# Start-up reordering: load order, per-tile release of the split input, and the input norm's sum of squares shared between the GPSIMD and Vector engines

A Trainium2 kernel in raw Bass, reviewed for correctness before it was run.

## The reference

~~~python
import math
import jax, jax.numpy as jnp
from jax import lax
import numpy as np
D_MODEL = 2048
BATCH = 1
SEQ = 256
DEPTH = 1
CHUNK = 64
Q_BLOCK = 128
MLA_HEADS = 8
MLA_Q_LORA = 512
MLA_KV_LORA = 256
MLA_NOPE = 128
MLA_ROPE = 64
MLA_V = 128
ROPE_THETA = 10000.0
FOX_HEADS = 8
FOX_HEAD_DIM = 128
D_FF = 4 * D_MODEL
EPS = 1e-6
OFF_CQ = 0
OFF_CKV = OFF_CQ + MLA_Q_LORA
OFF_KR = OFF_CKV + MLA_KV_LORA
OFF_FQ = OFF_KR + MLA_ROPE
OFF_FK = OFF_FQ + FOX_HEADS * FOX_HEAD_DIM
OFF_FV = OFF_FK + FOX_HEADS * FOX_HEAD_DIM
OFF_FF = OFF_FV + FOX_HEADS * FOX_HEAD_DIM
OFF_G = OFF_FF + FOX_HEADS
D_IN = OFF_G + 2 * D_MODEL
kernel_name = "hybrid_mla_fox_gated_block"
def rmsnorm(x, g):
    xf = x.astype(jnp.float32)
    y = xf * lax.rsqrt(jnp.mean(xf * xf, axis=-1, keepdims=True) + EPS)
    return (y * g.astype(jnp.float32)).astype(x.dtype)
def rope_tables(seq_len):
    pos = jnp.arange(seq_len, dtype=jnp.float32)
    inv = 1.0 / (ROPE_THETA ** (jnp.arange(0, MLA_ROPE, 2, dtype=jnp.float32) / MLA_ROPE))
    ang = pos[:, None] * inv[None, :]
    return jnp.cos(ang), jnp.sin(ang)
def apply_rope(x, cos, sin):
    half = x.shape[-1] // 2
    x1, x2 = x[..., :half], x[..., half:]
    c = cos.astype(x.dtype)
    s = sin.astype(x.dtype)
    return jnp.concatenate([x1 * c - x2 * s, x1 * s + x2 * c], axis=-1)
def block_attention(q, k, v, scale, chunk_causal, cum=None):
    B, H, S, Dq = q.shape
    Dv = v.shape[-1]
    nb = S // Q_BLOCK
    qb = q.reshape(B, H, nb, Q_BLOCK, Dq).transpose(2, 0, 1, 3, 4)
    k_pos = jnp.arange(S)
    xs = (jnp.arange(nb), qb)
    if cum is not None:
        cb = cum.reshape(B, H, nb, Q_BLOCK).transpose(2, 0, 1, 3)
        xs = xs + (cb,)
    def one_block(args):
        i, q_blk = args[0], args[1]
        s = jnp.einsum('bhqd,bhkd->bhqk', q_blk, k,
                       preferred_element_type=jnp.float32) * scale
        q_pos = i * Q_BLOCK + jnp.arange(Q_BLOCK)
        if chunk_causal:
            mask = (k_pos // CHUNK)[None, :] <= (q_pos // CHUNK)[:, None]
        else:
            mask = k_pos[None, :] <= q_pos[:, None]
        if cum is not None:
            c_blk = args[2]
            s = s + c_blk[..., :, None] - cum[:, :, None, :]
        s = jnp.where(mask, s, -jnp.inf)
        p = jax.nn.softmax(s, axis=-1)
        return jnp.einsum('bhqk,bhkd->bhqd', p.astype(v.dtype), v)
    out = lax.map(one_block, xs)
    return out.transpose(1, 2, 0, 3, 4).reshape(B, H, S, Dv)
def mla_branch(proj, q_norm, w_uq, kv_norm, w_ukv, cos, sin):
    B, S, _ = proj.shape
    cq = rmsnorm(proj[..., OFF_CQ:OFF_CKV], q_norm)
    q = (cq @ w_uq).reshape(B, S, MLA_HEADS, MLA_NOPE + MLA_ROPE).transpose(0, 2, 1, 3)
    ckv = rmsnorm(proj[..., OFF_CKV:OFF_KR], kv_norm)
    kv = (ckv @ w_ukv).reshape(B, S, MLA_HEADS, MLA_NOPE + MLA_V).transpose(0, 2, 1, 3)
    k_nope, v = kv[..., :MLA_NOPE], kv[..., MLA_NOPE:]
    k_rope = apply_rope(proj[:, None, :, OFF_KR:OFF_FQ], cos, sin)
    q = jnp.concatenate([q[..., :MLA_NOPE], apply_rope(q[..., MLA_NOPE:], cos, sin)], axis=-1)
    k = jnp.concatenate(
        [k_nope, jnp.broadcast_to(k_rope, (B, MLA_HEADS, S, MLA_ROPE))], axis=-1)
    o = block_attention(q, k, v, 1.0 / math.sqrt(MLA_NOPE + MLA_ROPE), chunk_causal=True)
    return o.transpose(0, 2, 1, 3).reshape(B, S, MLA_HEADS * MLA_V)
def fox_branch(proj, f_bias):
    B, S, _ = proj.shape
    def heads(a):
        return a.reshape(B, S, FOX_HEADS, FOX_HEAD_DIM).transpose(0, 2, 1, 3)
    q = heads(proj[..., OFF_FQ:OFF_FK])
    k = heads(proj[..., OFF_FK:OFF_FV])
    v = heads(proj[..., OFF_FV:OFF_FF])
    logf = jax.nn.log_sigmoid((proj[..., OFF_FF:OFF_G] + f_bias).astype(jnp.float32))
    cum = jnp.cumsum(logf, axis=1).transpose(0, 2, 1)
    o = block_attention(q, k, v, 1.0 / math.sqrt(FOX_HEAD_DIM), chunk_causal=False, cum=cum)
    return o.transpose(0, 2, 1, 3).reshape(B, S, FOX_HEADS * FOX_HEAD_DIM)
def setup_inputs(seed: int = 0) -> dict:
    key = jax.random.key(seed)
    ks = jax.random.split(key, 20)
    f32 = jnp.float32
    def w(k, shape, fan_in):
        return jax.random.normal(k, shape, f32) * (fan_in ** -0.5)
    def gain(k, shape):
        return 1.0 + 0.02 * jax.random.normal(k, shape, f32)
    return {
        "x": jax.random.normal(ks[0], (BATCH, SEQ, D_MODEL), f32),
        "attn_norm": gain(ks[1], (DEPTH, D_MODEL)),
        "w_in": w(ks[2], (DEPTH, D_MODEL, D_IN), D_MODEL),
        "fox_f_bias": jax.random.uniform(ks[3], (DEPTH, FOX_HEADS), f32, 1.0, 6.0),
        "q_norm": gain(ks[4], (DEPTH, MLA_Q_LORA)),
        "w_uq": w(ks[5], (DEPTH, MLA_Q_LORA, MLA_HEADS * (MLA_NOPE + MLA_ROPE)), MLA_Q_LORA),
        "kv_norm": gain(ks[6], (DEPTH, MLA_KV_LORA)),
        "w_ukv": w(ks[7], (DEPTH, MLA_KV_LORA, MLA_HEADS * (MLA_NOPE + MLA_V)), MLA_KV_LORA),
        "w_mla_branch": w(ks[8], (DEPTH, MLA_HEADS * MLA_V, D_MODEL), MLA_HEADS * MLA_V),
        "w_fox_branch": w(ks[9], (DEPTH, FOX_HEADS * FOX_HEAD_DIM, D_MODEL), FOX_HEADS * FOX_HEAD_DIM),
        "w_out": w(ks[10], (DEPTH, D_MODEL, D_MODEL), D_MODEL),
        "mlp_norm": gain(ks[11], (DEPTH, D_MODEL)),
        "w_up": w(ks[12], (DEPTH, D_MODEL, D_FF), D_MODEL),
        "w_down": w(ks[13], (DEPTH, D_FF, D_MODEL), D_FF),
        "final_norm": gain(ks[14], (D_MODEL,)),
    }
def reference(x, attn_norm, w_in, fox_f_bias, q_norm, w_uq, kv_norm, w_ukv,
              w_mla_branch, w_fox_branch, w_out, mlp_norm, w_up, w_down, final_norm):
    S = x.shape[1]
    cos, sin = rope_tables(S)
    h = x
    for l in range(DEPTH):
        xn = rmsnorm(h, attn_norm[l])
        proj = xn @ w_in[l]
        y_mla = mla_branch(proj, q_norm[l], w_uq[l], kv_norm[l], w_ukv[l], cos, sin) @ w_mla_branch[l]
        y_fox = fox_branch(proj, fox_f_bias[l]) @ w_fox_branch[l]
        gates = jax.nn.sigmoid(proj[..., OFF_G:])
        g_mla, g_fox = gates[..., :D_MODEL], gates[..., D_MODEL:]
        h = h + (g_mla * y_mla + g_fox * y_fox) @ w_out[l]
        hn = rmsnorm(h, mlp_norm[l])
        u = jnp.square(jax.nn.relu(hn @ w_up[l]))
        h = h + u @ w_down[l]
    return rmsnorm(h, final_norm)
_drawn_inputs = setup_inputs
def setup_inputs(seed=0):
    import zlib
    import numpy as np
    out = dict(_drawn_inputs(seed))
    spreads = {}
    factors = {'attn_norm': 8.0, 'q_norm': 8.0, 'kv_norm': 8.0, 'mlp_norm': 9.471, 'final_norm': 7.739}
    for name, (base, spread) in spreads.items():
        noise = np.random.default_rng([zlib.crc32(name.encode()), seed]).standard_normal(out[name].shape)
        drawn = base * np.exp(spread * noise) if base else spread * noise
        out[name] = __import__('jax').numpy.asarray(drawn.astype(out[name].dtype))
    for name, factor in factors.items():
        out[name] = (out[name] * factor).astype(out[name].dtype)
    return out
~~~

## The kernel before

This version passed the check below.

Parts that the change does not touch are left out, as marked.

~~~python
import math
from contextlib import ExitStack
import numpy as np
import concourse.bass as bass
from concourse import mybir
F32 = mybir.dt.float32
F32R = mybir.dt.float32r
ALU = mybir.AluOpType
ACT = mybir.ActivationFunctionType
AX = mybir.AxisListType
P = 128
D = 2048
T = 256
TB = T // P
CHUNK = 64
HEADS = 8
DH = 128
ROPE = 64
Q_LORA, KV_LORA = 512, 256
D_FF = 4 * D
ROPE_THETA = 10000.0
EPS = 1e-6
KT = D // P
KQ, KKV = Q_LORA // P, KV_LORA // P
OFF_CKV = Q_LORA
OFF_KR = OFF_CKV + KV_LORA
OFF_FQ = OFF_KR + ROPE
OFF_FK = OFF_FQ + HEADS * DH
OFF_FV = OFF_FK + HEADS * DH
OFF_FF = OFF_FV + HEADS * DH
OFF_G = OFF_FF + HEADS
SLABS, COLS = 4, 256
UNIT = SLABS * COLS
RING = 4
WARM_UPS = 7
MLP_PARTS = 2
FF_GROUPS = D_FF // COLS // MLP_PARTS
FOX_SCALE = 1.0 / math.sqrt(DH)
MLA_SCALE = 1.0 / math.sqrt(DH + ROPE)
MASKED = -3.0e38
FF = ROPE
class Stage:
    def __init__(self, name, groups, units):
        self.name, self.groups, self.units = name, groups, units
        self.g0 = self.u0 = 0
def make_stages():
    stages = [
        Stage("cq", Q_LORA // COLS, KT // SLABS),
        Stage("ckv", KV_LORA // COLS, KT // SLABS),
        Stage("krff", 1, KT // SLABS // 2),
# ... lines 51 to 71 left out
STAGES, N_GROUPS, N_UNITS = make_stages()
S = {s.name: s for s in STAGES}
# ... lines 74 to 82 left out
DUE = make_due()
C_IDENT = 0
C_MASK_FOX = C_IDENT + P
C_MASK_MLA = C_MASK_FOX + 3 * P
C_COS = C_MASK_MLA + 3 * P
C_SIN = C_COS + T
C_ONE = C_SIN + T
C_PART = C_ONE + 1
C_LEFT = C_PART + 2
C_RIGHT_M = C_LEFT + 2
C_RIGHT_N = C_RIGHT_M + HEADS
C_EPS = C_RIGHT_N + HEADS
C_COUNT = C_EPS + 1
G_ATTN = 0
G_Q = G_ATTN + KT
G_KV = G_Q + KQ
G_MLP = G_KV + KKV
G_FINAL = G_MLP + KT
G_FBIAS = G_FINAL + KT
G_COUNT = G_FBIAS + 1
# ... lines 103 to 128 left out
def program(nc, stream, x_t, consts, gains, out_t):
# ... lines 130 to 135 left out
    H = 48 * kib
# ... lines 137 to 150 left out
    A = o + 25 * kib
# ... lines 152 to 157 left out
    B = A + 32 * kib
# ... lines 159 to 167 left out
    C = B + 32 * kib
# ... lines 169 to 185 left out
    E = C + 32 * kib
# ... lines 187 to 197 left out
    with ctx:
        sem = lambda name: ctx.enter_context(nc.semaphore(name))
        bank = ctx.enter_context(nc.psum_tensor("bank", [P, 8, 512], F32))
# ... lines 201 to 208 left out
        X_LOADED = (32, 16, 16, 16)
# ... lines 210 to 261 left out
        X_NORM, Q_NORM, KV_NORM, MLP_NORM, LAST_NORM = range(5)
# ... lines 263 to 265 left out
        OUT_PIECES = [slice(0, 1), *(slice(k, k + 2) for k in range(1, KT - 1, 2)), slice(KT - 1, KT)]
        FROM_X = ("cq", "ckv", "krff", "fq", "fk", "fv", "gates")
        SHORT0, SHORT_GROUPS = S["uq_nope"].g0, S["y_fox"].g0 - S["uq_nope"].g0
        def run(eng, stage, first, last, body):
# ... lines 270 to 279 left out
            elif last > first:
                with eng.Fori(0, (last - first) // 2) as i:
                    body(i * 2 + first, first)
                    body(i * 2 + (first + 1), first + 1)
        def slots_of(stage, g, j):
            if stage.units == 0.5:
                return [(stage.u0 + g // 2, (stage.u0 + j // 2) % RING)]
# ... lines 287 to 290 left out
        LOOP_FROM = {"fk": 2, "gates": 10, "y_mla": 3, "up0": 2}
# ... lines 292 to 322 left out
        def wait_for_banks(pe, stage, g, j):
            n = stage.g0 + j - SHORT0
            if 0 <= n < 2:
                pe.wait_ge(o_split, HEADS // 2)
            elif n in (2, 3) or 6 <= n < SHORT_GROUPS:
                pe.wait_ge(group_out, g + (stage.g0 - 3))
            elif stage.g0 + j >= 2:
                pe.wait_ge(group_out, g + (stage.g0 - 1))
        assert pair_of(S['ukv_v'], 0) == 4
        def halves_until(stage, g):
            halves = int(2 * stage.units)
            return g * halves + (int(2 * stage.u0) + halves)
        @block.sync
        def _(sp):
            for n in range(RING):
                sp.dma_start(x_in[:, 4 * n:4 * n + 4], x_t[:, 4 * n:4 * n + 4]).then_inc(x_loaded[n], 16)
                sp.dma_start(raw[:, n], stream[n]).then_inc(unit_loaded[n], 16)
            with sp.Fori(1, N_UNITS // RING) as turn:
                for k in range(RING):
                    sp.wait_ge(unit_split, turn * RING + (k + 1 - RING))
                    sp.dma_start(raw[:, k], stream[bass.ds(turn * RING + k, 1)].rearrange("a p s c -> p (a s) c"))\
                      .then_inc(unit_loaded[k], 16)
            for i, tiles in enumerate(OUT_PIECES):
                sp.wait_ge(final_done, i + 1)
                sp.dma_start(out_t[:, tiles], final[:, tiles]).then_inc(stored, 16)
            sp.wait_ge(stored, 16 * len(OUT_PIECES))
        @block.gpsimd
        def _(pool):
            nc.gpsimd.memset(k_rope[:], 0.0).then_inc(zeroed, 1)
            for i in range(4):
                x4 = x_in[:, 4 * i:4 * i + 4]
                pool.wait_ge(x_loaded[i], X_LOADED[i])
                nc.gpsimd.tensor_tensor(x_sq[:, i], x4, x4, ALU.mult).then_inc(x_squared, 1)
                if i:
                    pool.wait_ge(x_squared, 2 * i)
                    nc.gpsimd.tensor_tensor(x_sq[:, 0], x_sq[:, 0], x_sq[:, i], ALU.add).then_inc(x_squared, 1)
            pool.wait_ge(x_squared, 7)
            nc.gpsimd.tensor_tensor(x_sq[:, 0, 0:2], x_sq[:, 0, 0:2], x_sq[:, 0, 2:4],
                                    ALU.add).then_inc(squares_ready, 1)
            nc.gpsimd.memset(sq_sum[:], 0.0).then_inc(zeroed, 1)
            nc.gpsimd.memset(left[:].bitcast(F32), 0.0).then_inc(zeroed, 1)
            nc.gpsimd.memset(right[:].bitcast(F32), 0.0).then_inc(zeroed, 1)
            pool.wait_ge(qkv_squared, 1)
            nc.gpsimd.tensor_tensor(cq_sq[:, 0:2], cq_sq[:, 0:2], cq_sq[:, 2:4], ALU.add).then_inc(pool_step, 1)
            pool.wait_ge(pool_step, 1)
            nc.gpsimd.tensor_tensor(cq_sq[:, 0], cq_sq[:, 0], cq_sq[:, 1], ALU.add).then_inc(squares_ready, 1)
            pool.wait_ge(qkv_squared, 2)
            nc.gpsimd.tensor_tensor(ckv_sq[:, 0], ckv_sq[:, 0], ckv_sq[:, 1], ALU.add).then_inc(squares_ready, 1)
            for g in range(2):
                pool.wait_ge(qr_swapped, g + 1)
                table = lambda c: cst[:, c:c + T].unsqueeze(1).broadcast_to([P, 2, T])
                nc.gpsimd.tensor_tensor(qr_swap[:, g], qr_swap[:, g], table(C_SIN), ALU.mult).then_inc(pool_step, 1)
                nc.gpsimd.tensor_tensor(qr_z[:, g], qr_z[:, g], table(C_COS), ALU.mult).then_inc(pool_step, 1)
                pool.wait_ge(pool_step, 2 * (g + 1) + 1)
                nc.gpsimd.tensor_tensor(qr[:, 2 * g:2 * g + 2], qr_z[:, g], qr_swap[:, g],
                                        ALU.add).then_inc(rope_ready, 1)
            pool.wait_ge(gate_done, S["gates"].groups)
            for g in range(S["y_fox"].groups):
                gs = slice(KT + 2 * g, KT + 2 * g + 2)
                pool.wait_ge(group_out, S["y_fox"].g0 + g + 1)
                nc.gpsimd.tensor_tensor(gate[:, gs], gate[:, gs], pair_sum[:, g % 2], ALU.mult).then_inc(pair_used, 1)
            pool.wait_ge(halves_used, halves_until(S["y_fox"], S["y_fox"].groups - 1))
            pool.dma_start(resid[:], x_t).then_inc(resid_in, 16)
            done = S["y_fox"].groups
            pool.wait_ge(pair_used, done)
            for g in range(S["y_mla"].groups):
                pool.wait_ge(group_out, S["y_mla"].g0 + g + 1)
                gs = slice(2 * g, 2 * g + 2)
                nc.gpsimd.tensor_tensor(gate[:, gs], gate[:, gs], pair_sum[:, g % 2], ALU.mult).then_inc(pair_used, 1)
                pool.wait_ge(pair_used, done + g + 1)
                if g >= 2:
                    pool.wait_ge(full_split, g - 1)
                nc.gpsimd.tensor_tensor(full[:, g % 2], gate[:, gs], gate[:, KT + 2 * g:KT + 2 * g + 2],
                                        ALU.add).then_inc(full_ready, 1)
        @block.tensor
        def _(pe):
            def norm_sum(norm, b, tiles):
                if norm == MLP_NORM:
                    pe.wait_ge(resid_summed, S["w_out"].groups)
                else:
                    pe.wait_ge(squares_ready, norm + 1)
                for tb in range(TB):
                    for i, tile in enumerate(tiles):
# ... lines 406 to 412 left out
                    for tb in range(TB):
                        last = nc.tensor.matmul(bank[:, 6 + tb, 0:1], tile[:, tb * P:tb * P + P],
                                                cst[:, C_ONE:C_ONE + 1], start=i == 0, stop=i == len(tiles) - 1)
                last.then_inc(squares_summed, 1)
            def spread(norm, b):
                pe.wait_ge(rstd_col_done, norm + 1)
                for tb in range(TB):
                    last = nc.tensor.transpose(bank[:, b, tb * P:tb * P + P],
                                               rstd_col[:, norm, tb:tb + 1].broadcast_to([P, P]),
                                               cst[:, C_IDENT:C_IDENT + P])
                last.then_inc(rstd_spread, 1)
            def product(ps, slot, s, col, x, first, end):
                nc.tensor.matmul(ps, hl[:, slot, s, 0, col:col + P], x.rearrange("p h t -> p (h t)"),
                                 start=first, stop=False)
                return nc.tensor.matmul(ps[:, T:], hl[:, slot, s, 1, col:col + P], x[:, 0], start=False, stop=end)
            def group(stage, g, j, moving, k_tiles, values=False, narrow=False, ready=None):
                b0 = pair_of(stage, j)
                wait_for_banks(pe, stage, g, j)
                k = 0
                units = slots_of(stage, g, j)
                for ui, (n, slot) in enumerate(units):
                    pe.wait_ge(unit_split, n + 1)
                    slabs = range(SLABS)
                    if stage.units == 0.5:
                        slabs = range(2 * (j % 2), 2 * (j % 2) + 2)
                    if ready is not None:
                        ready(ui)
                    if stage is STAGES[-1] and j == stage.groups - 1 and ui == len(units) - 1:
                        for b in range(2):
                            for s in slabs:
                                last = product(bank[:, b0 + b], slot, s, P * b, moving(k + s), False, s == SLABS - 1)
                            last.then_inc(halves_used, 1)
                        k += SLABS
                        continue
                    for s in slabs:
                        for sub in range(2 if narrow else 1):
                            x = moving(k)
                            first, end = k == 0, k == k_tiles - 1
                            for b in range(1 if narrow else 2):
                                ps = bank[:, b0 + b]
                                if values:
                                    tok = slice(b * P, b * P + P)
                                    nc.tensor.matmul(ps, x[:, 0, tok], hl[:, slot, s].rearrange("p h c -> p (h c)"),
                                                     start=first, stop=False)
                                    last = nc.tensor.matmul(ps[:, T:], x[:, 1, tok], hl[:, slot, s, 0],
                                                            start=False, stop=end)
                                else:
                                    last = product(ps, slot, s, P * (sub if narrow else b), x, first, end)
                            k += 1
                        if s % 2:
                            last.then_inc(halves_used, 1)
                assert k == k_tiles
            def x_ready(ui):
                pe.wait_ge(x_split, ui + 1)
            def x_ready_then_sum(ui):
                if ui == 1:
                    pe.wait_ge(consts_in, 16)
                    norm_sum(X_NORM, 4, [x_sq[:, 0, k] for k in range(2)])
                elif ui == 2:
                    spread(X_NORM, 4)
            def spread_q_kv(ui):
                if ui == 3:
                    spread(Q_NORM, 4)
                    spread(KV_NORM, 5)
            def resid_ready(ui):
                pe.wait_ge(resid_split, 2 * (ui + 1))
                if ui == 3:
                    norm_sum(MLP_NORM, 4, [sq_sum[:, 0, k] for k in range(2)])
            def spread_mlp(ui):
                if ui == 0:
                    spread(MLP_NORM, 4)
            def plain(stage, tile, k_tiles, first=0, last=None, **kw):
                last = stage.groups if last is None else last
                def body(g, j):
# ... lines 487 to 517 left out
            def mix(i, branch):
# ... lines 519 to 529 left out
                                            prob_t[:, hh, 2], start=False, stop=True)
                last.then_inc(mixed, 1)
            def attend(stage, tile, k_tiles, branch, **kw):
                scores(0, branch)
                for g in range(8):
                    group(stage, g, g, lambda k: tile[:, k], k_tiles, **kw)
                    if g % 2 == 0:
                        transposes(g // 2, branch)
                        if g < 6:
                            scores(g // 2 + 1, branch)
                    else:
                        mix(g // 2, branch)
            pe.wait_ge(zeroed, 1)
            for _ in range(WARM_UPS):
                nc.tensor.matmul(bank[:, 7, 0:T], k_rope[:, 0, 0:P], k_rope[:, 1], start=True, stop=True)
            plain(S["cq"], x_hl, KT, last=1, ready=x_ready)
            plain(S["cq"], x_hl, KT, first=1, ready=x_ready_then_sum)
            plain(S["ckv"], x_hl, KT)
            plain(S["krff"], x_hl, KT, narrow=True)
            plain(S["fq"], x_hl, KT, last=1)
            pe.wait_ge(rstd_ready, X_NORM + 1)
            norm_sum(Q_NORM, 4, [cq_sq[:, 0]])
            norm_sum(KV_NORM, 5, [ckv_sq[:, 0]])
            plain(S["fq"], x_hl, KT, first=1, last=2, ready=spread_q_kv)
            plain(S["fq"], x_hl, KT, first=2)
            plain(S["fk"], x_hl, KT)
            plain(S["fv"], x_hl, KT, values=True)
            pe.wait_ge(scaled, S["fk"].g0 + S["fk"].groups)
            attend(S["gates"], x_hl, KT, "fox")
            plain(S["gates"], x_hl, KT, first=8)
            pe.wait_ge(norm_split, KQ + KKV)
            plain(S["uq_nope"], cq_hl, KQ)
# ... lines 562 to 566 left out
            attend(S["y_fox"], o_fox, HEADS, "mla")
            def mla_ready(ui):
                pe.wait_ge(o_split, HEADS // 2 + 2 * (ui + 1))
            plain(S["y_mla"], o_mla, HEADS, ready=mla_ready)
            def merged_ready(ui):
                pe.wait_ge(full_split, 2 * (ui + 1))
            plain(S["w_out"], m_hl, KT, ready=merged_ready)
            for i in range(MLP_PARTS):
# ... lines 575 to 579 left out
                else:
                    plain(up, hn_hl, KT)
                def hidden_ready(ui, base=FULL0[f"up{i}"]):
                    pe.wait_ge(full_split, base + 2 * (ui + 1))
                down = S[f"down{i}"]
                tail = 2 if down is STAGES[-1] else 0
# ... lines 586 to 590 left out
        def _(act):
            def unit_to_hi(n, slot):
                act.wait_ge(unit_loaded[slot], (n - slot) * (16 // RING) + 16)
                if not isinstance(n, int) or n >= RING:
                    units_free(n)
                nc.scalar.activation(hl[:, slot, :, 0], raw[:, slot], ACT.Copy).then_inc(unit_hi, 1)
            def units_free(n):
                act.wait_ge(halves_used, n * 2 - 2 * (RING - 1))
            def low_half(stage, g, j):
                b0 = pair_of(stage, j)
                act.wait_ge(halves_used, halves_until(stage, g))
                if stage.g0 + j >= 2:
                    act.wait_ge(group_out, g + (stage.g0 - 1))
                scale = {"fq": FOX_SCALE, "uq_nope": MLA_SCALE, "uq_rope": MLA_SCALE}.get(stage.name, 1.0)
                n = 1 if stage.name == "krff" else 2
                nc.scalar.activation(part[:, (stage.g0 + j) % 2, 0:n], bank[:, b0:b0 + n, T:], ACT.Copy,
                                     scale=scale).then_inc(group_low, 1)
            def root(norm, b, d):
                act.wait_ge(squares_summed, norm + 1)
                sums = bank[:, 6:8, 0] if norm == LAST_NORM else bank[:, b, T:T + TB]
                nc.scalar.activation(std_col[:, norm], sums, ACT.Sqrt, scale=1.0 / d,
                                     bias=cst[:, C_EPS:C_EPS + 1]).then_inc(std_done, 1)
            def square_resid(stage, g):
                act.wait_ge(resid_done, g + (RESID0[stage.name] + 1))
                nc.scalar.activation(sq[:], resid[:, bass.ds(2 * g, 2)], ACT.Square).then_inc(resid_squared, 1)
            def resid_gain(g, dst, gcol, done):
                for b in range(2):
                    nc.scalar.activation(dst(bass.ds(2 * g + b, 1)), resid[:, bass.ds(2 * g + b, 1)], ACT.Copy,
                                         scale=gain[:, bass.ds(2 * g + (gcol + b), 1)]).then_inc(done, 1)
            def norm_his(norm, kt, src, dst, gcol):
                for k in range(kt):
                    if k % 2 == 0:
                        act.wait_ge(normed, NORMED0[norm] + k // 2 + 1)
                    nc.scalar.activation(dst[:, k, 0], src[:, k], ACT.Copy,
                                         scale=gain[:, gcol + k:gcol + k + 1]).then_inc(norm_hi, 1)
            def sigmoids(g):
                nc.scalar.activation(gate[:, bass.ds(2 * g, 2)], gate[:, bass.ds(2 * g, 2)],
                                     ACT.Sigmoid).then_inc(gate_done, 1)
            def exps(i):
                act.wait_ge(max_ready, i + 1)
                for hh in range(2):
                    for q, piece in ((0, slice(0, 1)), (1, slice(1, 3))):
# ... lines 633 to 636 left out
            def prob_t_copy(i):
                act.wait_ge(transposed, i + 1)
                nc.scalar.activation(prob_t[:], bank[:, 6:8, 0:3 * P].rearrange("p b (k q) -> p b k q", k=3),
                                     ACT.Copy).then_inc(prob_t_ready, 1)
            def out_hi(i):
                dst = o_fox if i < 4 else o_mla
                act.wait_ge(mixed, i + 1)
                h = 2 * (i % 4)
                nc.scalar.activation(dst[:, h:h + 2, 0], bank[:, 6].rearrange("p (h t) -> p h t", h=2),
# ... lines 646 to 649 left out
                elif step % 2 == 0:
                    prob_t_copy(pair0 + step // 2)
                    if step < 6:
                        exps(pair0 + step // 2 + 1)
                else:
                    out_hi(pair0 + step // 2)
            def value_hi(stage, g, j, dst):
                f = g + FULL0[stage.name]
                if stage.name != "y_mla":
                    act.wait_ge(relu_ready, f + (1 - FULL0["up0"]))
                    nc.scalar.activation(full[:, j % 2], relu[:], ACT.Square).then_inc(full_ready, 1)
                act.wait_ge(full_ready, f + 1)
                nc.scalar.activation(dst[:, bass.ds(2 * g, 2), 0], full[:, j % 2], ACT.Copy).then_inc(full_hi, 1)
            act.dma_start(gain[:], gains).then_inc(x_loaded[0], 16)
            def split(stage, g, j, k):
                if stage.name == "cq" and g == 0:
                    act.wait_ge(x_loaded[k], X_LOADED[k])
                    for i in range(4 * k, 4 * k + 4):
                        nc.scalar.activation(x_hl[:, i, 0], x_in[:, i], ACT.Copy,
                                             scale=gain[:, G_ATTN + i:G_ATTN + i + 1]).then_inc(x_hi, 1)
                elif stage.name == "cq" and k == 3:
                    act.wait_ge(consts_in, 16)
                    root(X_NORM, 4, D)
                elif stage.name == "up0" and j == 1 and k == 2:
                    root(MLP_NORM, 4, D)
                unit_to_hi(*slots_of(stage, g, j)[k])
                if stage.name == "cq" and g == 0 and k == 3:
                    act.dma_start(cst[:], consts).then_inc(consts_in, 16)
            def take(stage, g, j):
                name = stage.name
                if stage is not STAGES[-1] or j < stage.groups - 1:
                    low_half(stage, g, j)
                if name == "ckv":
                    act.wait_ge(scaled, S["krff"].g0)
                    nc.scalar.activation(cq_sq[:], cq_z[:], ACT.Square).then_inc(qkv_squared, 1)
                    nc.scalar.activation(ckv_sq[:], ckv_z[:], ACT.Square).then_inc(qkv_squared, 1)
                elif name == "fq" and g == 0:
                    root(Q_NORM, 4, Q_LORA)
                    root(KV_NORM, 5, KV_LORA)
                elif name == "fq" and g == 1:
                    norm_his(Q_NORM, KQ, cq_n, cq_hl, G_Q)
                elif name == "fq" and g == 2:
                    norm_his(KV_NORM, KKV, ckv_n, ckv_hl, G_KV)
                elif name == "fk" and g == 0:
                    act.wait_ge(ff_abs, 1)
                    nc.scalar.activation(ff_c[FF:], ff_b[FF:], ACT.Exp, scale=-1.0).then_inc(ff_exp, 1)
                    act.wait_ge(ff_exp, 1)
                    nc.scalar.activation(ff_b[FF:], ff_c[FF:], ACT.Ln,
                                         bias=cst[FF:, C_ONE:C_ONE + 1]).then_inc(ff_ln, 1)
                elif name == "fv" and j == stage.groups - 1:
                    attention_step(-1, 0)
                elif name == "gates" and j < 8:
                    attention_step(g, 0)
                elif name == "gates":
                    act.wait_ge(scaled, g + stage.g0)
                    sigmoids(g - 8)
                    if j > 8:
                        sigmoids(g - 1)
                elif name == "uq_nope" and g == 0:
                    act.wait_ge(scaled, S["gates"].g0 + S["gates"].groups)
                    sigmoids(S["gates"].groups - 1)
                elif name == "ukv_v" and g == stage.groups - 1:
# ... lines 712 to 724 left out
                elif name == "down1":
                    if j < stage.groups - 1:
                        square_resid(stage, g)
                    else:
                        act.wait_ge(last_done, 2)
                    resid_gain(g, lambda k: final_gain[:, k], G_FINAL, gain_done)
            walk(act, split, take)
            root(LAST_NORM, 4, D)
        @block.vector
        def _(dve):
            steps = [0]
            def then_wait(ins):
                steps[0] += 1
                ins.then_inc(vec_step, 1)
                dve.wait_ge(vec_step, steps[0])
            def unit_to_lo(n, slot):
                dve.wait_ge(unit_hi, n + 1)
                nc.vector.tensor_tensor(hl[:, slot, :, 1], raw[:, slot], hl[:, slot, :, 0].bitcast(F32),
                                        ALU.subtract).then_inc(unit_split, 1)
            def high_half(stage, g, j):
                b0 = pair_of(stage, j)
# ... lines 746 to 766 left out
                else:
                    ins = nc.vector.tensor_tensor(dst, high, low, ALU.add)
                ins.then_inc(group_out, 1)
                if name not in FROM_X:
                    return
# ... lines 772 to 778 left out
                else:
                    ins = nc.vector.tensor_tensor(final_dst, total, rstd_both(X_NORM), ALU.mult)
                ins.then_inc(scaled, 1)
                dve.wait_ge(scaled, g + (stage.g0 + 1))
            def rstd_both(norm):
# ... lines 784 to 821 left out
            def forget_logits():
                f = slice(FF, P)
                then_wait(nc.vector.tensor_scalar(ff_a[f], kr_z[f], gain[f, G_FBIAS:G_FBIAS + 1], None, ALU.add))
                then_wait(nc.vector.scalar_tensor_tensor(ff_b[f], ff_a[f], -1.0, ff_a[f], ALU.mult, ALU.max))
                nc.vector.tensor_scalar(ff_a[f], ff_a[f], 0.0, None, ALU.min).then_inc(ff_abs, 1)
                dve.wait_ge(ff_abs, 1)
            def forget_sums():
                f = slice(FF, P)
                dve.wait_ge(ff_ln, 1)
                then_wait(nc.vector.tensor_tensor(ff_a[f], ff_a[f], ff_b[f], ALU.subtract))
                then_wait(nc.vector.tensor_tensor_scan(ff_c[f], cst[f, C_ONE:C_ONE + 1].broadcast_to([P - FF, T]), ff_a[f], 0.0,
                                                       ALU.mult, ALU.add))
                then_wait(nc.vector.tensor_copy(ff_hi[f], ff_c[f]))
                hi = ff_hi[f].bitcast(F32)
                nc.vector.tensor_tensor(ff_b[f], ff_c[f], hi, ALU.subtract)
                then_wait(nc.vector.tensor_scalar(ff_a[f], hi, cst[f, C_PART:C_PART + 1], None, ALU.mult))
                then_wait(nc.vector.scalar_tensor_tensor(ff_c[f], ff_b[f], cst[f, C_PART + 1:C_PART + 2], ff_a[f],
                                                         ALU.mult, ALU.add))
                then_wait(nc.vector.tensor_scalar(left[f], ff_c[f], cst[f, C_LEFT:C_LEFT + 1],
                                                  cst[f, C_LEFT + 1:C_LEFT + 2], ALU.mult, ALU.add))
            def bias_factor(i):
# ... lines 843 to 845 left out
                for hh in range(2):
                    h = 2 * i + hh
                    ins = nc.vector.tensor_scalar(right[f, hh], ff_c[f], cst[f, C_RIGHT_M + h:C_RIGHT_M + h + 1],
                                                  cst[f, C_RIGHT_N + h:C_RIGHT_N + h + 1], ALU.mult, ALU.add)
                ins.then_inc(bias_ready, 1)
            def maxima(i):
                dve.wait_ge(scored, i + 1)
                c = C_MASK_FOX if i < 4 else C_MASK_MLA
                mask = cst[:, c:c + 3 * P].unsqueeze(1).broadcast_to([P, 2, 3 * P])
                then_wait(nc.vector.tensor_tensor(prob[:].rearrange("p h k q -> p h (k q)"), bank[:, 4:6, 0:3 * P],
                                                  mask, ALU.add))
                nc.vector.tensor_reduce(cols[:, 0, 0:2], prob[:, :, 0], AX.X, ALU.max)
                then_wait(nc.vector.tensor_reduce(cols[:, 0, 2:4], prob[:, :, 1:3].rearrange("p h k q -> p h (k q)"),
                                                  AX.X, ALU.max))
                nc.vector.tensor_scalar(cols[:, 1], cols[:, 0], -1.0, None, ALU.mult).then_inc(max_ready, 1)
                if i < 3:
                    bias_factor(i + 1)
            def normalize(i):
                dve.wait_ge(exp_done, 4 * (i + 1))
                then_wait(nc.vector.reciprocal(cols[:, 3], cols[:, 2]))
                for hh in range(2):
                    for q, piece in ((0, slice(0, 1)), (1, slice(1, 3))):
                        c = 2 * q + hh
                        ins = nc.vector.tensor_scalar(prob[:, hh, piece], prob[:, hh, piece],
                                                      cols[:, 3, c:c + 1], None, ALU.mult)
                ins.then_inc(prob_ready, 1)
            def out_lo(i):
                dst = o_fox if i < 4 else o_mla
                dve.wait_ge(o_hi, i + 1)
                h = 2 * (i % 4)
                nc.vector.tensor_tensor(dst[:, h:h + 2, 1], bank[:, 6].rearrange("p (h t) -> p h t", h=2),
                                        dst[:, h:h + 2, 0].bitcast(F32), ALU.subtract).then_inc(o_split, 1)
            def attention_step(step, pair0):
                if step == -1:
# ... lines 880 to 887 left out
            def value_lo(stage, g, j, dst):
                f = g + FULL0[stage.name]
                dve.wait_ge(full_hi, f + 1)
                nc.vector.tensor_tensor(dst[:, bass.ds(2 * g, 2), 1], full[:, j % 2],
                                        dst[:, bass.ds(2 * g, 2), 0].bitcast(F32),
                                        ALU.subtract).then_inc(full_split, 1)
            def swap_queries(g):
                summed(S["uq_rope"], g)
                swap_halves(qr_swap[:, g], qr_z[:, g], P).then_inc(qr_swapped, 1)
            def add_resid(stage, g):
                summed(stage, g)
                two = bass.ds(2 * g, 2)
                nc.vector.tensor_tensor(resid[:, two], resid[:, two], zsum[:], ALU.add).then_inc(resid_done, 1)
                dve.wait_ge(resid_done, g + (RESID0[stage.name] + 1))
                if stage.name == "w_out":
                    for b in range(2):
                        one = bass.ds(2 * g + b, 1)
                        dve.wait_ge(resid_hi, g * 2 + (b + 1))
                        ins = nc.vector.scalar_tensor_tensor(
                            hn_hl[:, one, 1], resid[:, one], gain[:, bass.ds(2 * g + (G_MLP + b), 1)],
                            hn_hl[:, one, 0].bitcast(F32), ALU.mult, ALU.subtract)
                    ins.then_inc(resid_split, 1)
                    sum_resid_squares(stage, g, 0)
                elif stage.name == "down1":
                    sum_resid_squares(stage, g, 1)
            def last_resid(stage, g):
                b0 = pair_of(stage, g)
                for b in range(2):
                    k = 2 * g + b
                    dve.wait_ge(halves_used, 2 * N_UNITS - 1 + b)
                    then_wait(nc.vector.tensor_tensor(zsum[:, b], bank[:, b0 + b, 0:T], resid[:, k], ALU.add))
                    nc.vector.tensor_tensor(resid[:, k], zsum[:, b], bank[:, b0 + b, T:],
                                            ALU.add).then_inc(last_done, 1)
                    dve.wait_ge(last_done, b + 1)
                    nc.vector.tensor_tensor(sq[:, b], resid[:, k], resid[:, k], ALU.mult).then_inc(resid_summed, 1)
            def hidden(stage, g, j):
                summed(stage, g)
                f = g + FULL0[stage.name]
                nc.vector.scalar_tensor_tensor(relu[:], zsum[:], 0.0, rstd_both(MLP_NORM), ALU.max,
                                               ALU.mult).then_inc(relu_ready, 1)
                dve.wait_ge(relu_ready, f + (1 - FULL0["up0"]))
                value_lo(stage, g, j, u_hl)
            def split(stage, g, j, k):
                if stage.name == "cq" and g == 0:
                    for i in range(4 * k, 4 * k + 4):
                        dve.wait_ge(x_hi, i + 1)
                        ins = nc.vector.scalar_tensor_tensor(
                            x_hl[:, i, 1], x_in[:, i], gain[:, G_ATTN + i:G_ATTN + i + 1],
                            x_hl[:, i, 0].bitcast(F32), ALU.mult, ALU.subtract)
                    ins.then_inc(x_split, 1)
                elif stage.name == "cq" and k == 3:
                    reciprocal_rms(X_NORM)
                elif stage.name == "up0" and j == 1 and k == 2:
                    reciprocal_rms(MLP_NORM)
                unit_to_lo(*slots_of(stage, g, j)[k])
            def take(stage, g, j):
                name = stage.name
                if name == "cq" and g == 0:
                    take_rstd(X_NORM)
                elif name == "w_out" and j == 0:
                    dve.wait_ge(resid_in, 16)
                if stage is STAGES[-1] and j == stage.groups - 1:
                    last_resid(stage, g)
                    return
                high_half(stage, g, j)
                if name == "krff":
                    dve.wait_ge(consts_in, 16)
                    dve.wait_ge(zeroed, 4)
                    rotate_keys()
                elif name == "fq" and g == 0:
                    reciprocal_rms(Q_NORM)
# ... lines 959 to 992 left out
            for tiles in OUT_PIECES:
                dve.wait_ge(gain_done, tiles.stop)
                n = tiles.stop - tiles.start
                nc.vector.tensor_tensor(final[:, tiles], final_gain[:, tiles],
                                        bank[:, 5, 0:T].unsqueeze(1).broadcast_to([P, n, T]),
                                        ALU.mult).then_inc(final_done, 1)
def pack_stream(w_in, w_uq, w_ukv, w_mla_branch, w_fox_branch, w_out, w_up, w_down):
    stream = np.empty((N_UNITS, P, SLABS, COLS), w_in.dtype)
    at = [0]
    def columns(w, k_first=0, k_count=None):
        k_count = w.shape[0] // P if k_count is None else k_count
        w = w[k_first * P:(k_first + k_count) * P]
# ... lines 1005 to 1038 left out
def kernel(x, attn_norm, w_in, fox_f_bias, q_norm, w_uq, kv_norm, w_ukv,
# ... lines 1040 to 1054 left out
    aps = [nc.dram_tensor(k, v.shape, F32, kind="ExternalInput").ap() for k, v in arrays.items()]
    out_t = nc.dram_tensor("out_t", (P, KT, T), F32, kind="ExternalOutput").ap()
# ... lines 1057 to 1061 left out
~~~

## The change

The change shortens the start of the kernel, before the matmul stream is steady. Weight units are loaded and split ahead of the matching quarter of `x`, and the Tensor engine is released per 128-row tile of `x_hl` instead of per four tiles. The folding of `x_sq` is divided: GPSIMD squares all four quarters and adds one pair, and the Vector engine adds the other pair and finishes. The norm's matmuls and its spread move to tiles 6 and 11 of the second `cq` group, so that they meet data that is already ready, and one warm-up matmul is dropped.

~~~diff
--- before.py
+++ after.py
@@ -29,11 +29,10 @@
 OFF_FV = OFF_FK + HEADS * DH
 OFF_FF = OFF_FV + HEADS * DH
 OFF_G = OFF_FF + HEADS
 SLABS, COLS = 4, 256
-UNIT = SLABS * COLS
 RING = 4
-WARM_UPS = 7
+WARM_UPS = 6
 MLP_PARTS = 2
 FF_GROUPS = D_FF // COLS // MLP_PARTS
 FOX_SCALE = 1.0 / math.sqrt(DH)
 MLA_SCALE = 1.0 / math.sqrt(DH + ROPE)
@@ -334,10 +333,10 @@
             return g * halves + (int(2 * stage.u0) + halves)
         @block.sync
         def _(sp):
             for n in range(RING):
+                sp.dma_start(raw[:, n], stream[n]).then_inc(unit_loaded[n], 16)
                 sp.dma_start(x_in[:, 4 * n:4 * n + 4], x_t[:, 4 * n:4 * n + 4]).then_inc(x_loaded[n], 16)
-                sp.dma_start(raw[:, n], stream[n]).then_inc(unit_loaded[n], 16)
             with sp.Fori(1, N_UNITS // RING) as turn:
                 for k in range(RING):
                     sp.wait_ge(unit_split, turn * RING + (k + 1 - RING))
                     sp.dma_start(raw[:, k], stream[bass.ds(turn * RING + k, 1)].rearrange("a p s c -> p (a s) c"))\
@@ -352,14 +351,10 @@
             for i in range(4):
                 x4 = x_in[:, 4 * i:4 * i + 4]
                 pool.wait_ge(x_loaded[i], X_LOADED[i])
                 nc.gpsimd.tensor_tensor(x_sq[:, i], x4, x4, ALU.mult).then_inc(x_squared, 1)
-                if i:
-                    pool.wait_ge(x_squared, 2 * i)
-                    nc.gpsimd.tensor_tensor(x_sq[:, 0], x_sq[:, 0], x_sq[:, i], ALU.add).then_inc(x_squared, 1)
-            pool.wait_ge(x_squared, 7)
-            nc.gpsimd.tensor_tensor(x_sq[:, 0, 0:2], x_sq[:, 0, 0:2], x_sq[:, 0, 2:4],
-                                    ALU.add).then_inc(squares_ready, 1)
+            pool.wait_ge(x_squared, 4)
+            nc.gpsimd.tensor_tensor(x_sq[:, 0], x_sq[:, 0], x_sq[:, 1], ALU.add).then_inc(x_squared, 1)
             nc.gpsimd.memset(sq_sum[:], 0.0).then_inc(zeroed, 1)
             nc.gpsimd.memset(left[:].bitcast(F32), 0.0).then_inc(zeroed, 1)
             nc.gpsimd.memset(right[:].bitcast(F32), 0.0).then_inc(zeroed, 1)
             pool.wait_ge(qkv_squared, 1)
@@ -424,9 +419,9 @@
             def product(ps, slot, s, col, x, first, end):
                 nc.tensor.matmul(ps, hl[:, slot, s, 0, col:col + P], x.rearrange("p h t -> p (h t)"),
                                  start=first, stop=False)
                 return nc.tensor.matmul(ps[:, T:], hl[:, slot, s, 1, col:col + P], x[:, 0], start=False, stop=end)
-            def group(stage, g, j, moving, k_tiles, values=False, narrow=False, ready=None):
+            def group(stage, g, j, moving, k_tiles, values=False, narrow=False, ready=None, at_tile=None):
                 b0 = pair_of(stage, j)
                 wait_for_banks(pe, stage, g, j)
                 k = 0
                 units = slots_of(stage, g, j)
@@ -445,8 +440,10 @@
                         k += SLABS
                         continue
                     for s in slabs:
                         for sub in range(2 if narrow else 1):
+                            if at_tile is not None:
+                                at_tile(k)
                             x = moving(k)
                             first, end = k == 0, k == k_tiles - 1
                             for b in range(1 if narrow else 2):
                                 ps = bank[:, b0 + b]
@@ -461,15 +458,15 @@
                             k += 1
                         if s % 2:
                             last.then_inc(halves_used, 1)
                 assert k == k_tiles
-            def x_ready(ui):
-                pe.wait_ge(x_split, ui + 1)
-            def x_ready_then_sum(ui):
-                if ui == 1:
+            def x_ready(k):
+                pe.wait_ge(x_split, k + 1)
+            def x_norm(k):
+                if k == 6:
                     pe.wait_ge(consts_in, 16)
-                    norm_sum(X_NORM, 4, [x_sq[:, 0, k] for k in range(2)])
-                elif ui == 2:
+                    norm_sum(X_NORM, 4, [x_sq[:, 0, i] for i in range(2)])
+                elif k == 11:
                     spread(X_NORM, 4)
             def spread_q_kv(ui):
                 if ui == 3:
                     spread(Q_NORM, 4)
@@ -541,10 +538,10 @@
                         mix(g // 2, branch)
             pe.wait_ge(zeroed, 1)
             for _ in range(WARM_UPS):
                 nc.tensor.matmul(bank[:, 7, 0:T], k_rope[:, 0, 0:P], k_rope[:, 1], start=True, stop=True)
-            plain(S["cq"], x_hl, KT, last=1, ready=x_ready)
-            plain(S["cq"], x_hl, KT, first=1, ready=x_ready_then_sum)
+            plain(S["cq"], x_hl, KT, last=1, at_tile=x_ready)
+            plain(S["cq"], x_hl, KT, first=1, at_tile=x_norm)
             plain(S["ckv"], x_hl, KT)
             plain(S["krff"], x_hl, KT, narrow=True)
             plain(S["fq"], x_hl, KT, last=1)
             pe.wait_ge(rstd_ready, X_NORM + 1)
@@ -661,21 +658,21 @@
                 act.wait_ge(full_ready, f + 1)
                 nc.scalar.activation(dst[:, bass.ds(2 * g, 2), 0], full[:, j % 2], ACT.Copy).then_inc(full_hi, 1)
             act.dma_start(gain[:], gains).then_inc(x_loaded[0], 16)
             def split(stage, g, j, k):
+                if stage.name == "cq" and g == 1 and k == 3:
+                    act.wait_ge(consts_in, 16)
+                    root(X_NORM, 4, D)
+                elif stage.name == "up0" and j == 1 and k == 2:
+                    root(MLP_NORM, 4, D)
+                unit_to_hi(*slots_of(stage, g, j)[k])
                 if stage.name == "cq" and g == 0:
                     act.wait_ge(x_loaded[k], X_LOADED[k])
                     for i in range(4 * k, 4 * k + 4):
                         nc.scalar.activation(x_hl[:, i, 0], x_in[:, i], ACT.Copy,
                                              scale=gain[:, G_ATTN + i:G_ATTN + i + 1]).then_inc(x_hi, 1)
-                elif stage.name == "cq" and k == 3:
-                    act.wait_ge(consts_in, 16)
-                    root(X_NORM, 4, D)
-                elif stage.name == "up0" and j == 1 and k == 2:
-                    root(MLP_NORM, 4, D)
-                unit_to_hi(*slots_of(stage, g, j)[k])
-                if stage.name == "cq" and g == 0 and k == 3:
-                    act.dma_start(cst[:], consts).then_inc(consts_in, 16)
+                    if k == 3:
+                        act.dma_start(cst[:], consts).then_inc(consts_in, 16)
             def take(stage, g, j):
                 name = stage.name
                 if stage is not STAGES[-1] or j < stage.groups - 1:
                     low_half(stage, g, j)
@@ -927,20 +924,27 @@
                                                ALU.mult).then_inc(relu_ready, 1)
                 dve.wait_ge(relu_ready, f + (1 - FULL0["up0"]))
                 value_lo(stage, g, j, u_hl)
             def split(stage, g, j, k):
-                if stage.name == "cq" and g == 0:
-                    for i in range(4 * k, 4 * k + 4):
-                        dve.wait_ge(x_hi, i + 1)
-                        ins = nc.vector.scalar_tensor_tensor(
-                            x_hl[:, i, 1], x_in[:, i], gain[:, G_ATTN + i:G_ATTN + i + 1],
-                            x_hl[:, i, 0].bitcast(F32), ALU.mult, ALU.subtract)
-                    ins.then_inc(x_split, 1)
-                elif stage.name == "cq" and k == 3:
+                if stage.name == "cq" and g == 1 and k == 3:
                     reciprocal_rms(X_NORM)
                 elif stage.name == "up0" and j == 1 and k == 2:
                     reciprocal_rms(MLP_NORM)
                 unit_to_lo(*slots_of(stage, g, j)[k])
+                if stage.name == "cq" and g == 0:
+                    for i in range(4 * k, 4 * k + 4):
+                        dve.wait_ge(x_hi, i + 1)
+                        nc.vector.scalar_tensor_tensor(
+                            x_hl[:, i, 1], x_in[:, i], gain[:, G_ATTN + i:G_ATTN + i + 1],
+                            x_hl[:, i, 0].bitcast(F32), ALU.mult, ALU.subtract).then_inc(x_split, 1)
+                elif stage.name == "cq" and k == 0:
+                    dve.wait_ge(x_squared, 4)
+                    then_wait(nc.vector.tensor_tensor(x_sq[:, 2], x_sq[:, 2], x_sq[:, 3], ALU.add))
+                elif stage.name == "cq" and k == 1:
+                    dve.wait_ge(x_squared, 5)
+                    then_wait(nc.vector.tensor_tensor(x_sq[:, 0], x_sq[:, 0], x_sq[:, 2], ALU.add))
+                    nc.vector.tensor_tensor(x_sq[:, 0, 0:2], x_sq[:, 0, 0:2], x_sq[:, 0, 2:4],
+                                            ALU.add).then_inc(squares_ready, 1)
             def take(stage, g, j):
                 name = stage.name
                 if name == "cq" and g == 0:
                     take_rstd(X_NORM)
~~~

## The check

The check is the build for the chip, then a run in the instruction-level simulator with its race detector on. The run must end, and the outputs must be finite and agree with the reference within bounds. The ways it can end:

A. it passes
B. a data race: two accesses to the same memory (SBUF, PSUM or DRAM) that nothing orders, a PSUM bank conflict among them
C. a semaphore race: a wait that different increments can meet, or an increment or clear that is not ordered with a wait and can change what the wait sees
D. deadlock or hang: instructions wait on each other for ever, whether the build finds the cycle, the simulator stops, or the run times out
E. NaN or inf turns up in an output or on the way
F. wrong values: finite, but they differ from the reference by more than the check allows
G. a read of memory that was never written or still holds another tile's data, or an access out of bounds
H. the build refuses the kernel: no space, an operand or instruction that the hardware rules do not allow, or a check of the builder such as low-precision accumulation
I. the chip stops the program with an error

## The review, before the run

**The sum of squares (most changed ordering).** GPSIMD issues four multiplies, which bring `x_squared` to 4. It waits for 4, adds quarter 1 into quarter 0, and reaches 5. Only GPSIMD increments this semaphore, and the fifth increment sits behind its own wait, so a wait for 4 needs all four multiplies.

The Vector engine waits for 4, then adds quarter 3 into quarter 2 under `then_wait`. Meanwhile GPSIMD touches only quarters 0 and 1, so the two are disjoint. The Vector engine then waits for 5, adds quarter 2 into quarter 0 under `then_wait`, and folds `0:2` with `2:4`, incrementing `squares_ready`. Both same-engine read-after-writes have their semaphore, one of the cures that the Trainium skill's VectorE page names.

**`squares_ready` now has two incrementing engines.** The Vector engine makes increment 1; GPSIMD makes 2 and 3. If GPSIMD could come first, the X_NORM wait for 1 would be met wrongly.

It cannot. GPSIMD waits on `qkv_squared`, and ACT gives that after `act.wait_ge(scaled, S["krff"].g0)`, which is 3. `scaled` follows `take_rstd(X_NORM)`, which needs the spread, `rstd_col_done`, `root` and `squares_summed`. That last comes after the Tensor engine's own wait on `squares_ready`. The chain closes.

**`x_split`.** It now counts 16 increments, one per Vector instruction, against `pe.wait_ge(x_split, k + 1)` for k = 0..15. The increments come from one in-order engine. Each low half waits `x_hi >= i + 1`, so the wait also covers the ACT-written high half. The second `cq` group needs no wait, because the first consumed all 16.

**Deadlock at tiles 6 and 11.**
- Tile 6 lies in unit 5, so PE has passed `unit_split >= 6`. The Vector engine's next work after splitting unit 5 is the final fold, which needs only GPSIMD. `consts` is issued by ACT in group 0, where ACT waits only on loads.
- ACT's `root` and the Vector engine's `reciprocal_rms` come before unit 7 in `split(cq, 1, 3)`. They need `squares_summed`, already issued at tile 6.
- Tile 11 lies in unit 6, whose split comes before both, so `rstd_col_done` arrives without PE reaching unit 7.
- `units_free` for units 4 to 7 asks for `halves_used` of 2, 4, 6 and 8, all given by group 0.
- `take_rstd` needs the spread at tile 11, which depends on nothing after it.

**Loads.** The first eight SP DMAs wait for nothing, and each target has its own semaphore. `x_loaded[0]` still needs 32, from `x_in` and `gain`. The ring refill still waits on `unit_split`, which follows both readers of `raw`. ACT and the Vector engine reorder unit and `x` work in the same way.

**PSUM.** The norm sums and spread use bank 4, as before. The open `cq` group uses another pair, so `start` in bank 4 cannot clear its written bits; the skill's PSUM page limits that clearing to one bank. ACT reads the sums before the spread overwrites the bank, through `std_done` and `rstd_col_done`. The warm-ups still target bank 7 with a zeroed `k_rope`.

**Python details.** `at_tile` defaults to `None`, runs before the product, and does not disturb `last`. **Python details.** In `cq`, g and k are integers, so `then_wait`'s static count holds.

**Numerics.** Only the order of an fp32 sum of positive squares changes.

**Least trusted place.** GPSIMD's memsets of `sq_sum`, `left` and `right` may now run while the Vector engine still reads `x_sq`. Before, `pool.wait_ge(x_squared, 7)` had retired every read of quarters 1 to 3. An overlap in the hidden address map would be a race. `sq_sum` must keep its zeros until `w_out`, which argues for space of its own; `left` and `right` hold theirs only until fox attention. Two smaller risks are a hidden wait on the old totals of `x_split` (4) or `x_squared` (7), and a hidden use of `UNIT`. The shown waits were all updated.

Chances: A 87%, B 5%, C 2%, D 2%, E 0.5%, F 1%, G 0.5%, H 1.5%, I 0.5%.

Forecast: A.

## The result

The version passed the check.

## Which parts matter

Each of these was run through the same check:

- the change without its part at lines 338 to 361 (from `sp.dma_start(x_in[:, 4 * n:4 * n + 4], x_t[:, 4 * n:4 * n + 4]).then_i`) of the kernel before: failed with a data race ("RaceCondition: Single-core race (core 0) / READ(x_sq_76) without proper synchronization with prior op WRITE(x_sq_76) which is Pool instruction #12, but this READ is only synchronized with Pool instructions through #10. / Prior Instruction I-193 :  PL TensorTensor wait:S[x_loaded3]>=16 out=[dt.float32@x_sq_76_set+3072:[[4096, 128], [1, 1024]]] in=[dt.float32@x_in_78_set+3072:[[4096, 128], [1, 1024]], dt.float32@x_in_78_set+3072:[[4096, 128], [1, 1024]]] op=AluOpType.mult  update:S[x_squared]++1")
- the change without its part at lines 665 to 677 (from `if stage.name == "cq" and g == 0:`) of the kernel before: passed the check
- the change without its part at lines 931 to 943 (from `if stage.name == "cq" and g == 0:`) of the kernel before: deadlocked ("DeadlockException: Deadlock detected! / simulate(): machine quiescent with 52 timeline(s) still parked — deadlock: /   core 0 I-196: parked on SemWait { wait: SyncWait { sync_type: semaphore, id: 119, ant_name: Some("qkv_squared"), wait_mode: sem_ge_imm, wait_value: Some(1), wait_reg: None }, receive_overhead_ns: 35 }")

## Why

**What decides it.** The full change passed the build, the simulator and its race detector. Two of the three runs with a part left out failed, and they show which counts carry the change.

**`x_squared` and the value 4.** The new GPSIMD order is four multiplies, then `pool.wait_ge(x_squared, 4)`, then one add that brings the semaphore to 5. A value of 4 therefore means that all four quarters are squared. That makes the Vector engine's `dve.wait_ge(x_squared, 4)` enough before it reads `x_sq[:, 2]` and `x_sq[:, 3]`.

The run without lines 338 to 361 keeps the old GPSIMD order under the new Vector code. There the adds sit between the multiplies: multiply 0 gives 1, multiply 1 gives 2, the first add 3, multiply 2 gives 4, the second add 5, multiply 3 gives 6, the third add 7. The value 4 is now met before quarter 3 is squared.

The tool reports this race. The unordered write is the multiply that waits `S[x_loaded3]>=16` and writes `x_sq_76_set+3072`, which is quarter 3 at 1024 elements each. In that run GPSIMD's own last add in the loop also reads that quarter, but behind its wait for 6; the other reader in the code shown is the Vector engine's first add. This part also holds the new load order; the load order alone was not run.

**`x_split` and tile-by-tile release.** The Tensor engine now waits `pe.wait_ge(x_split, k + 1)` for k from 0 to 15, and the Vector engine increments once per tile. Both sides must change together.

The run without lines 931 to 943 restores one increment per four tiles, 4 in all. In code order, the Tensor engine is in the first `cq` group and tile 4 asks for 5. The Vector engine's fourth and last increment belongs to the fourth unit of the same group. The Tensor engine thus waits for the Vector engine, which has no such increment left.

The printed message names another wait, `qkv_squared` at 1. That is GPSIMD's wait after its memsets. ACT supplies it in `take` of `ckv`, after `act.wait_ge(scaled, S["krff"].g0)`, and `scaled` needs Tensor results. It is downstream.

The same run also lacks the final fold, so X_NORM's `squares_ready` would never come. By the code the `x_split` wait is reached first; the message does not show this.

**`squares_ready` with two sources.** The Vector engine gives increment 1. GPSIMD's increments come after `qkv_squared`, which lies behind `scaled`, `take_rstd(X_NORM)` and the X_NORM sum itself. They cannot arrive early. No run isolates this.

**Tiles 6 and 11.** Tile 6 is in unit 5, whose split precedes the final fold. Tile 11 is in unit 6. `root` and `reciprocal_rms` stand before unit 7 in the `split` functions, so the spread never waits on a unit that waits on it. Moving either behind a unit that needs later Tensor progress would risk a cycle; not run.

**ACT's order.** The run without lines 665 to 677 passed. ACT may convert `x` before the unit or after it. Both orders feed the same waits on `unit_hi` and `x_hi`.

**Not settled.** Where `sq_sum`, `left` and `right` lie relative to `x_sq` is not shown; the pass only says that the detector found no race. Six warm-ups against seven, and the moves to tiles 6 and 11, were not run apart.

## On a chip

The pass says nothing of whether the start is faster, which the code suggests is the purpose. The Trainium skill's page on TensorE and its clock gate says that the warm-up depends on a free-running window of about 3.4 µs, so what six warm-up matmuls do instead of seven has to be measured. No chip run is shown.

## The review in hindsight

The forecast was right. The deciding step was the count: "Only GPSIMD increments this semaphore, and the fifth increment sits behind its own wait, so a wait for 4 needs all four multiplies." The run with the old GPSIMD order confirms that this is a point on which the change rests, since there the same 4 is met too soon. The count of 16 for `x_split` was the second such point, and the deadlock with the Vector part left out agrees with it, though that run lacks the final fold too.

The place named as least trusted, the memsets beside the Vector engine's reads of `x_sq`, raised no race. The concern was fairly marked as depending on an address map that is not shown. The remark that ACT and the Vector engine reorder in the same way is true but not needed: the run with ACT's old order passed.

## What to carry to other kernels

When work moves between engines, recount what each waited value of a semaphore means under the new order of increments. Here 4 meant "all squared" only once the adds no longer sat between the multiplies, and the old order gave a data race. When a release becomes finer, change the increments and the waits together, since old increments under new waits deadlocked here. The wait that a deadlock message prints may lie far downstream of the cause.
